# A change to a kernel

A Trainium2 kernel in Tile. Each change is traced through the code before it is run; then its result is given, and at the end why.

## The inputs

From the reference program:

~~~python
D_MODEL = 1024
BATCH = 1
SEQ = 512
DEPTH = 2
N_MIXERS = 2
N_POOL_LAYERS = (DEPTH + 1) // 2
N_ATTN_LAYERS = DEPTH // 2
ALPHA = (2.0 * DEPTH) ** 0.25
BETA = (8.0 * DEPTH) ** -0.25
LN_EPS = 1e-5
POOL_WINDOWS = (2, 4, 8, 16)
N_GROUPS = len(POOL_WINDOWS)
GROUP_W = D_MODEL // N_GROUPS
HEAD_DIM = 64
N_HEADS = D_MODEL // (2 * HEAD_DIM)
V_DIM = 2 * HEAD_DIM
D_ATTN = N_HEADS * V_DIM
Q_BLOCK = 128
NUM_BUCKETS = 32
MAX_EXACT = NUM_BUCKETS // 2
MAX_DISTANCE = 128
D_FF = ((int(math.ceil(8 * D_MODEL / 3)) + 255) // 256) * 256
kernel_name = "hybrid_pool_diffattn_deepnorm"
_drawn_inputs = setup_inputs
def setup_inputs(seed: int = 0) -> dict:
    key = jax.random.key(seed)
    ks = jax.random.split(key, 20)
    f32 = jnp.float32
    nrm = lambda k, s: jax.random.normal(k, s, f32)
    x = nrm(ks[0], (BATCH, SEQ, D_MODEL))
    pool_w = nrm(ks[1], (N_POOL_LAYERS, N_GROUPS, GROUP_W, GROUP_W)) * (GROUP_W ** -0.5) * BETA
    pool_scale = 1.0 + 0.02 * nrm(ks[2], (N_POOL_LAYERS, D_MODEL))
    w_qk = nrm(ks[3], (N_ATTN_LAYERS, D_MODEL, 2 * D_ATTN)) * (D_MODEL ** -0.5)
    w_v = nrm(ks[4], (N_ATTN_LAYERS, D_MODEL, D_ATTN)) * (D_MODEL ** -0.5) * BETA
    w_qkv = jnp.concatenate([w_qk, w_v], axis=-1)
    w_o = nrm(ks[5], (N_ATTN_LAYERS, D_ATTN, D_MODEL)) * (D_ATTN ** -0.5) * BETA
    lam_p = 0.1 * nrm(ks[6], (N_ATTN_LAYERS, 4, HEAD_DIM))
    subln_g = 1.0 + 0.02 * nrm(ks[7], (N_ATTN_LAYERS, V_DIM))
    rel_table = 0.5 * nrm(ks[8], (NUM_BUCKETS, N_HEADS))
    w_gate = nrm(ks[9], (DEPTH, D_MODEL, D_FF)) * (D_MODEL ** -0.5) * BETA
    w_up = nrm(ks[10], (DEPTH, D_MODEL, D_FF)) * (D_MODEL ** -0.5) * BETA
    w_down = nrm(ks[11], (DEPTH, D_FF, D_MODEL)) * (D_FF ** -0.5) * BETA
    ln_mix_g = 1.0 + 0.02 * nrm(ks[12], (DEPTH, D_MODEL))
    ln_mix_b = 0.02 * nrm(ks[13], (DEPTH, D_MODEL))
    ln_ffn_g = 1.0 + 0.02 * nrm(ks[14], (DEPTH, D_MODEL))
    ln_ffn_b = 0.02 * nrm(ks[15], (DEPTH, D_MODEL))
    return {"x": x, "pool_w": pool_w, "pool_scale": pool_scale, "w_qkv": w_qkv, "w_o": w_o,
            "lam_p": lam_p, "subln_g": subln_g, "rel_table": rel_table, "w_gate": w_gate,
            "w_up": w_up, "w_down": w_down, "ln_mix_g": ln_mix_g, "ln_mix_b": ln_mix_b,
            "ln_ffn_g": ln_ffn_g, "ln_ffn_b": ln_ffn_b}
def setup_inputs(seed=0):
    import zlib
    import numpy as np
    out = dict(_drawn_inputs(seed))
    spreads = {}
    factors = {'pool_scale': 8.0, 'subln_g': 8.0}
    for name, (base, spread) in spreads.items():
        noise = np.random.default_rng([zlib.crc32(name.encode()), seed]).standard_normal(out[name].shape)
        drawn = base * np.exp(spread * noise) if base else spread * noise
        out[name] = __import__('jax').numpy.asarray(drawn.astype(out[name].dtype))
    for name, factor in factors.items():
        out[name] = (out[name] * factor).astype(out[name].dtype)
    return out
~~~

## The kernel

This version passes the check below. Parts that the changes do not touch are left out, as marked.

~~~python
import math
from contextlib import ExitStack
import ml_dtypes
import numpy as np
import concourse.bass as bass
import concourse.tile as tile
from concourse import mybir
from concourse._compat import with_exitstack
from concourse.masks import make_identity
F32 = mybir.dt.float32
F32R = mybir.dt.float32r
BF16 = mybir.dt.bfloat16
AF = mybir.ActivationFunctionType
ALU = mybir.AluOpType
P = 128
S = 512
D = 1024
FF = 2816
DEPTH = 2
KB = D // P
SB = S // P
FB = FF // P
# ... lines 23 to 25 left out
GW = D // 4
# ... lines 27 to 35 left out
BAND = 144
OFF = [0, 128, 384, 768]
AOFF = [896, 256, 640, 0]
AW = 1408
NSC = 1280
WBUFS = 6
RAWS = 5
# ... lines 43 to 49 stand in the diff
@with_exitstack
def trunk(ctx, tc, x, wall, pscale, lam_p, subln, table, lng, lnb, band, first, onehot, out):
    nc = tc.nc
    keep = ctx.enter_context(tc.tile_pool(name="keep", bufs=1))
    ps = ctx.enter_context(tc.tile_pool(name="ps", bufs=8, space=bass.MemoryType.PSUM))
    dram = ctx.enter_context(tc.tile_pool(name="dram", bufs=1, space=bass.MemoryType.DRAM))
    def bank(name):
        return ps.tile([P, 512], F32, tag="bank", name=name)
    xt = keep.tile([P, 2, 2, KB, 256], F32R, name="xt")
    def region(name):
        return keep.tile([P, 8192], F32R, tag="region", name=name)
# ... lines 61 to 70 left out
            c = slice(d * 512, (d + 1) * 512)
            nc.sync.dma_start(out=res[:, s, c], in_=x[s * P : (s + 1) * P, c])
    parts = {}
    raws = {}
    fetched = [0]
    divided = [0]
    attn = 2 + 3 * FB
    vrow = {c: attn + 2 * c for c in range(4)}
# ... lines 79 to 86 stand in the diff
        + list(range(qrow + 4, qrow + 2 * HEADS))
    )
    rows_of_wall = [0, 1] + rows_of_ffn(0, 2)
    attn = len(rows_of_wall)
    rows_of_wall += order_of_rows + list(range(qrow + 2 * HEADS, qrow + 3 * HEADS))
    rows_of_wall += rows_of_ffn(1, qrow + 3 * HEADS)
    total = len(rows_of_wall)
    added = {attn + 6 + r: vrow[1] + r for r in range(2)}
    by_dma = {attn + c for c in (9, *range(12, 24))}
    def fetch(upto):
        while fetched[0] < min(upto, total):
            c = fetched[0]
            raws[c] = keep.tile([P, 1024], F32, tag="raw", name=f"raw{c}", bufs=RAWS)
            nc.sync.dma_start(out=raws[c], in_=wall[rows_of_wall[c]])
            if c in added:
                nc.gpsimd.dma_start(out=raws[c], in_=wall[added[c]], accum_op=ALU.add)
            fetched[0] += 1
    def split(dst_h, dst_l, src, scale=1.0, low=None):
        if scale != 1.0:
            nc.scalar.mul(dst_h, src, scale)
            nc.vector.scalar_tensor_tensor(
                dst_l, src, scale, dst_h.bitcast(F32), op0=ALU.mult, op1=ALU.subtract
            )
        else:
            nc.scalar.copy(dst_h, src)
            (low or nc.vector).tensor_tensor(dst_l, src, dst_h.bitcast(F32), op=ALU.subtract)
    def ready(upto, low=None):
        while divided[0] < min(upto, total):
# ... lines 115 to 118 left out
            if c in by_dma:
                nc.scalar.copy(h, raw)
                nc.scalar.mul(l, raw, -1.0)
                nc.gpsimd.dma_start(
                    out=l, in_=wall[rows_of_wall[c]].bitcast(F32R), accum_op=ALU.add
                )
            else:
                split(h, l, raw, low=low)
# ... lines 127 to 153 left out
        gb = keep.tile([P, 2, D], F32, tag="gb", name=f"gb{n}")
# ... lines 155 to 157 left out
    def residual(s, d, acc, scale=ALPHA):
        z = res[:, s, d * 512 : (d + 1) * 512]
        nc.vector.scalar_tensor_tensor(z, z, scale, acc, op0=ALU.mult, op1=ALU.add)
    stats = {}
    def stat(n, s, d):
        if (n, s) not in stats:
            stats[n, s] = keep.tile([P, 2, 6], F32, tag="st", name=f"st{n}_{s}", bufs=4)
        nc.vector.bn_stats(stats[n, s][:, d, :], res[:, s, d * 512 : (d + 1) * 512])
    scales = {}
    def spread_of(n, s):
        mv = keep.tile([P, 2], F32, tag="mv", name=f"mv{n}_{s}", bufs=2)
        nc.vector.bn_aggr(mv, stats.pop((n, s)))
        rs = keep.tile([P, 1], F32, tag="rs", name=f"rs{n}_{s}", bufs=2)
        nc.vector.tensor_scalar(rs, mv[:, 1:2], scalar1=EPS, scalar2=None, op0=ALU.add)
        nc.gpsimd.tensor_tensor(rs, rs, mhalf, op=ALU.pow)
        scales[n, s] = (mv, rs)
    def norm(n, s, done=None):
# ... lines 175 to 183 left out
        gb = gbs[n]
# ... lines 185 to 189 left out
        for c in halves:
            nc.vector.scalar_tensor_tensor(
                z[:, c], z[:, c], rs, gb[:, 1, c], op0=ALU.mult, op1=ALU.add
            )
            done(s, c)
    def affine(n, s):
        z = res[:, s, :]
        gb = gbs[n]
        nc.vector.tensor_tensor(z, z, gb[:, 0, :], op=ALU.mult)
        nc.vector.tensor_tensor(z, z, gb[:, 1, :], op=ALU.add)
    turns = {}
    def transposed(n, s):
        turns[n, s] = [bank(f"pt{n}_{s}_{i}") for i in range(2)]
# ... lines 203 to 208 left out
    def turned(n, s, kept=None):
        for i, pt in enumerate(turns.pop((n, s))):
            if kept:
                y = kept[i][:, :, s % 2 * P : (s % 2 + 1) * P]
            else:
                y = keep.tile([P, 4, P], F32, tag="y", name=f"y{n}_{s}_{i}", bufs=2)
# ... lines 215 to 224 left out
            split(*(xt[:, s // 2, j, 4 * i : 4 * i + 4, o : o + P] for j in range(2)), y)
    def turned_apart(n, s):
        o = (s % 2) * P
        pts = turns.pop((n, s))
        ys = [
            keep.tile([P, 4, P], F32, tag="y", name=f"y{n}_{s}_{i}", bufs=2) for i in range(2)
# ... lines 231 to 237 left out
        def in_full(i):
            for k in range(4):
                a, bias, scale = affine_of(i, k)
                nc.vector.tensor_scalar(
                    ys[i][:, k, :], a, scalar1=scale, scalar2=bias, op0=ALU.mult, op1=ALU.add
# ... lines 243 to 247 left out
        nc.scalar.copy(hs[1], ys[1])
# ... lines 249 to 258 left out
    def tall_step(step):
        if step == 0:
            talls.append(keep.tile([P, 2, D], F32, tag="gb", name="tall"))
            nc.sync.dma_start(out=talls[0], in_=two_rows(0))
        else:
            nc.gpsimd.dma_start(out=talls[0], in_=two_rows(step), accum_op=ALU.add)
    lines = dram.tile([HEADS, LINE], F32, name="lines")
    ctx.enter_context(tc.manual_schedule())
    with tc.tile_pool(name="pool", bufs=1) as pp:
# ... lines 268 to 298 left out
        def split_x(s, d, low=None):
            c = slice(d * 512, (d + 1) * 512)
            split(xnh[:, s, c], xnl[:, s, c], res[:, s, c], low=low)
# ... lines 302 to 305 left out
        warm = bank("warm")
# ... lines 307 to 311 left out
        split(fh[:16, :, 0:16], fl[:16, :, 0:16], d0)
        split_x(0, 1)
        split(sch, scl, scrow)
        split_x(1, 0)
        nc.scalar.copy(bh[:, :, P : P + BAND], bnd)
# ... lines 317 to 328 left out
        def pool_weights(c):
            h, l = weight_pair(f"pw{c}") if c else first_pair
            split(h, l, raws.pop(c))
            pw.append((h, l))
# ... lines 333 to 336 left out
        made = {(0, g): bank(f"pool0_{g}") for g in range(4)}
        def spread():
            for c in range(2):
                scb.append(bank(f"sc{c}"))
# ... lines 341 to 343 left out
        def low(t, ks):
            parts = ((xnh, fh), (xnh, fl), (xnl, fh)) if t == 0 else ((xnh, bh), (xnl, bh))
            for d in range(2):
                for e, (a, b) in enumerate(parts):
# ... lines 348 to 363 left out
        def split_pooled(half, *groups):
            for g in groups:
                c = slice(half * 256, (half + 1) * 256)
                split(
# ... lines 368 to 372 left out
        def mixed(s, *ds):
            if s not in mixes:
                mixes[s] = [bank(f"mix{s}_{d}") for d in range(2)]
            acc = mixes[s]
            for g in [2 * d + i for d in ds for i in range(2)]:
                h, l = pw[g // 2]
                o = acc[g // 2][:, (g % 2) * GW : (g % 2 + 1) * GW]
                for k in range(2):
                    kk = 2 * g + k
                    c0 = (g % 2) * 512 + k * GW
                    mm3(
                        o,
                        (ph[:, kk, s * P : (s + 1) * P], pl[:, kk, s * P : (s + 1) * P]),
                        (h[:, c0 : c0 + GW], l[:, c0 : c0 + GW]),
# ... lines 387 to 398 left out
        for g in range(4):
            made[1, g] = bank(f"pool1_{g}")
# ... lines 401 to 425 left out
        line = pp.tile([HEADS, LINE], F32, name="line")
        far = pp.tile([HEADS, 1], F32, name="far")
        nc.gpsimd.memset(line[:, NEAR:], 0.0)
        split(tbh, tbl, tb)
        nc.scalar.copy(ohr, oh_)
# ... lines 431 to 433 left out
        lines_bank = bank("lines")
# ... lines 435 to 455 left out
        nc.scalar.copy(far, lines_bank[:HEADS, NEAR - 1 :])
        nc.scalar.activation(
            line[:, :NEAR], lines_bank[:HEADS], AF.Identity, bias=far, scale=-1.0
        )
        nc.scalar.dma_start(out=lines, in_=line)
        load_gb(0)
    base = [2]
    ROWS = [slice(k, k + n) for k, n in PAIRS]
    def ffn(layer, late):
# ... lines 465 to 472 stand in the diff
            hid = fp.tile([P, FB, S], F32, name=f"hid{layer}")
            xs = region(f"xs{layer}").rearrange("p (m i k t) -> p m i k t", m=4, i=2, k=4)
            order = [k + j * HALF for k in range(HALF) for j in range(2)]
            tsum = dram.tile([4, len(PAIRS), P, 1024], F32, name=f"tsum{layer}")
            ssum = dram.tile([P, 2, 2, HALF, 256], F32, name=f"ssum{layer}")
            def block(i, b):
                if PAIRS[i][1] == 2:
                    return wall[down + 4 * i + b]
                return wall[down + 20 + b // 2][:, (b % 2) * 512 : (b % 2 + 1) * 512]
# ... lines 482 to 485 left out
            def fetch_item(j):
                p, i = items[j]
                w = 512 * PAIRS[i][1]
                t = keep.tile([P, 1024], F32, tag="raw", name=f"r{layer}_{j}", bufs=RAWS)[:, :w]
                src = {"P1": 0, "P2": 2, "Q3": 3}
                if p in src:
                    nc.sync.dma_start(out=t, in_=block(i, src[p]))
                else:
                    m = {"Q5": 0, "P6": 3, "P7": 1, "Q4": 2}[p]
                    nc.sync.dma_start(out=t, in_=tsum[m, i, :, :w])
                drops[j] = t
            def refill():
                while held[0] < RAWS:
                    if fetched[0] < c1:
# ... lines 500 to 506 left out
            chunks, number, steps = [], {}, []
            def step(kind, j):
                if kind == "cast" and steps and steps[-1][0] == "low":
                    steps.insert(len(steps) - 1, (kind, j))
                else:
                    steps.append((kind, j))
            def plain_chunk(key, c):
                number[key] = len(chunks)
                chunks.append((c, ()))
# ... lines 516 to 533 stand in the diff
                    chunks.append(todo[m])
                if not begun:
                    step("cast", number[k, 0, "pair"])
                order_of = (
                    "sum 1, cast 1, sum 4, cast 3, cast 4, low 1, sum 2, cast 2, low 2, low 4, "
                    "low 3, sum 6, cast 6, low 6"
                    if begun else
                    "low 0, sum 1, cast 1, sum 4, cast 3, cast 4, low 1, sum 2, cast 2, low 3, "
                    "low 2, sum 6, cast 5, cast 6, low 4, low 5, low 6"
                )
                for w in order_of.split(", "):
                    steps.append((w[:-2], number[k, int(w[-1]), "pair"]))
            uses = {}
            for kind, j in steps:
                c, pair = chunks[j]
                for d in pair if kind == "sum" else (c,):
                    uses[d] = (kind, j)
            halves = {j: parts[c0 + j] for j in range(divided[0] - c0)}
            finished = set(halves)
            while steps and steps[0][1] in finished:
                steps.pop(0)
            steps = [w for w in steps if w[1] not in finished]
            def advance(upto, strict=False):
                upto = min(upto, len(chunks))
                while not all(j in finished for j in range(upto)):
                    kind, j = steps.pop(1 if strict and steps[0][1] >= upto else 0)
                    c, pair = chunks[j]
                    refill()
                    t = raws[c]
                    if kind == "sum":
                        tt(t, raws[pair[0]], raws[pair[1]], op=ALU.add)
                    elif kind == "cast":
                        halves[j] = weight_pair(f"g{layer}_{j}")
                        nc.scalar.copy(halves[j][0], t)
                    else:
                        h, l = halves[j]
                        tt(l, t, h.bitcast(F32), op=ALU.subtract)
                        finished.add(j)
                    for d in set((c,) + pair):
                        if uses[d] == (kind, j):
                            raws.pop(d)
                            held[0] -= 1
            def ahead(upto):
                advance(upto)
                if upto > len(chunks):
                    prepare(upto - len(chunks), upto - len(chunks))
            def product(acc, j, lo, hi, apart=None):
                h, l = halves[j]
                if apart:
                    for i, (w, e, ks) in enumerate(apart):
                        for k in ks:
                            nc.tensor.matmul(
                                wide(acc, lo, hi), (h, l)[w][:, k * P : (k + 1) * P],
                                x_at(k, lo, hi)[e], start=i == 0 and k == ks[0],
                                stop=i == len(apart) - 1 and k == ks[-1],
                            )
                    return
                for k in range(KB):
                    mm3(
                        wide(acc, lo, hi),
                        (h[:, k * P : (k + 1) * P], l[:, k * P : (k + 1) * P]),
                        x_at(k, lo, hi),
                        k == 0,
                        k == KB - 1,
                    )
            def gated(f, pg, pu):
                sg = keep.tile([P, S], F32, tag="y", name=f"sg{layer}_{f}", bufs=2)
                nc.scalar.activation(sg, pg, AF.Silu)
                tt(hid[:, f, :], sg, pu, op=ALU.mult)
            def quarter(a, i, b):
                return xt[:, a, i, 4 * b : 4 * b + 4, :]
            def spare(row):
                return hid[:, row : row + 2, :].rearrange("p r (a t) -> p (r a) t", a=2)
            def sums_of_x():
                r0, r1, r2, r3 = spare(4), spare(15), spare(6), spare(17)
                def whole(t, a, b):
                    tt(t, quarter(a, 0, b).bitcast(F32), quarter(a, 1, b).bitcast(F32), op=ALU.add)
                def high(m, t):
                    nc.scalar.copy(xs[:, m, 0], t)
                def low(m, t):
                    tt(xs[:, m, 1], t, xs[:, m, 0].bitcast(F32), op=ALU.subtract)
                whole(r2, 0, 0)
                yield
                whole(r3, 0, 1)
                yield
                whole(r0, 1, 0)
                whole(r1, 1, 1)
                yield
                tt(r1, r0, r1, op=ALU.subtract)
                high(0, r1)
                tt(r0, r2, r0, op=ALU.subtract)
                high(2, r0)
                yield
                tt(r2, r1, r2, op=ALU.subtract)
                high(1, r2)
                low(0, r1)
                yield
                tt(r3, r3, r2, op=ALU.add)
                high(3, r3)
                low(1, r2)
                yield
                low(2, r0)
                yield
                low(3, r3)
                yield
            terms = {}
            rows_of = hid.rearrange("p (j k) t -> p j k t", j=2)
            def term_slice(k):
                return slice(k % 2 * 512, (k % 2 + 1) * 512)
            def load_terms(k):
                if k < HALF - 1:
                    c = down + 4 * (k // 2)
                    src = wall[c : c + 4][:, :, term_slice(k)].rearrange("(j r) p t -> p j r t", j=2)
                else:
                    src = wall[down + 20 : down + 22].rearrange("j p (r t) -> p j r t", r=2)
                if k == 1:
                    t = rows_of[:, :, 4:6, :]
                elif k % 2 == 0 and k < HALF - 1:
                    t = rows_of[:, :, 9:11, :]
                else:
                    t = keep.tile([P, 2, 2, 512], F32, tag="gb", name=f"b{layer}_{k}")
                for j in range(2):
                    nc.gpsimd.dma_start(out=t[:, j], in_=src[:, j])
                nc.gpsimd.dma_start(out=t[:, 0], in_=src[:, :, 1], accum_op=ALU.add)
                terms[k] = t
            def sum_terms(k):
                t = terms.pop(k)
                tt(t[:, 1, 1], t[:, 0, 0], t[:, 1, 1], op=ALU.add)
                tt(t[:, 1, 0], t[:, 1, 1], t[:, 1, 0], op=ALU.add)
# ... lines 663 to 671 left out
            behind = []
            def weight_sums():
                g = sum_terms(summed_rows[0])
                summed_rows[0] += 1
                next(g)
                behind.append(g)
            def sum_hidden(k):
                first, second = hid[:, k, :256], hid[:, k, 256:]
                a12, a22 = hid[:, k + HALF, :256], hid[:, k + HALF, 256:]
                u = fp.tile([P, 2, 256], F32, tag="u", name=f"u{layer}_{k}", bufs=1)
                v = fp.tile([P, 2, 2, 256], F32R, tag="v", name=f"v{layer}_{k}", bufs=1)
                tt(u[:, 0, :], first, second, op=ALU.subtract)
                tt(second, second, a22, op=ALU.subtract)
                tt(u[:, 1, :], a12, first, op=ALU.subtract)
                tt(u[:, 1, :], u[:, 1, :], second, op=ALU.add)
                yield
                nc.scalar.copy(v[:, :, 0, :], u)
                yield
                tt(v[:, :, 1, :], u, v[:, :, 0, :].bitcast(F32), op=ALU.subtract)
                yield
                nc.scalar.dma_start(out=ssum[:, :, :, k, :], in_=v.bitcast(F32))
            def catch_up():
                for g in list(behind):
                    if next(g, g) is g:
                        behind.remove(g)
            def split_item(j):
                w = 512 * PAIRS[items[j][1]][1]
                h, l = (t[:, :w] for t in weight_pair(f"d{layer}_{j}"))
                split(h, l, drops.pop(j))
                made[j] = (h, l)
            def left(j):
# ... lines 703 to 706 left out
                if p in ("P7", "Q3"):
                    nc.gpsimd.dma_start(out=t.bitcast(F32), in_=ssum[:, 0 if p == "P7" else 1, :, r, :])
                else:
                    q = slice(r.start + HALF, r.stop + HALF)
                    src = {
                        "P1": hid[:, r, :256], "Q5": hid[:, r, 256:], "P6": hid[:, r, :256],
                        "P2": hid[:, q, :256], "Q4": hid[:, q, 256:],
                    }[p]
                    if p == "P6":
                        tt(src, hid[:, r, 256:], src, op=ALU.subtract)
                    split(t[:, 0], t[:, 1], src)
                made[j] += (t[:, 0], t[:, 1])
            def prepare(upto, lefts):
                while prepared[0] < min(upto, len(items)):
# ... lines 721 to 724 left out
                while prepared[1] < min(lefts, len(items)):
                    left(prepared[1])
                    prepared[1] += 1
            accs = [(bank(f"g{layer}_{f}"), bank(f"u{layer}_{f}")) for f in range(early)]
            load_terms(0)
            load_terms(1)
            sums = sums_of_x()
            def both(t):
                return t.rearrange("p (f t) -> p f t", f=2)
            def half_product(acc, j, left, start, stop, high_first=False):
                h, l = halves[j]
                xh, xl = left
                terms_of = ((h, xh), (h, xl), (l, xh))
                places = [(f, kk) for f in range(2) for kk in range(4)]
                if high_first:
                    todo = [(f, kk, w, x) for w, x in terms_of for f, kk in places]
                else:
                    todo = [(f, kk, w, x) for f, kk in places for w, x in terms_of]
                for i, (f, kk, w, x) in enumerate(todo):
                    c = slice((4 * f + kk) * P, (4 * f + kk + 1) * P)
                    nc.tensor.matmul(
                        acc[:, f * 256 : (f + 1) * 256], w[:, c], x[:, kk, :],
                        start=start and i == 0,
                        stop=stop and i == len(todo) - 1,
                        skip_group_check=True,
                    )
            lefts = {
                "P1": [quarter(0, i, 0) for i in range(2)],
                "P2": [quarter(0, i, 1) for i in range(2)],
                "Q4": [quarter(1, i, 1) for i in range(2)],
            }
            for m, p in enumerate(("Q5", "P6", "P7", "Q3")):
                lefts[p] = [xs[:, m, i] for i in range(2)]
            ks = [range(4 * b, 4 * b + 4) for b in range(2)]
            by_part = [(0, 0, range(KB)), (0, 1, range(KB)), (1, 0, range(KB))]
# ... lines 760 to 767 stand in the diff
                        way = None
                        if layer == 0 and not lo:
                            way = by_part if f or i else by_half
                        elif layer == 0 and f == i == 0:
                            way = halved
                        product(accs[f][i], number[f, i], lo, lo + 256, way)
                        if not lo and (f, i) in late:
                            late[f, i]()
                        if not lo:
                            advance(ready_first, True)
                    if lo:
                        advance(2 * f + 8)
                        gated(order[f], *accs[f])
                        affine(n - 1, f)
                        catch_up()
                        weight_sums()
# ... lines 784 to 804 stand in the diff
                    catch_up()
# ... lines 806 to 812 stand in the diff
                if f % 2:
# ... lines 814 to 828 stand in the diff
                    j = number[k, GATE.index(p), "pair"]
                    half_product(
                        acc, j, lefts[p], p in ("P1", "Q5"), p in ("Q4", "Q3", "P2")
                    )
                    acc = both(acc)
                    if p == "P1":
                        nc.scalar.copy(both(bankB), acc)
                    elif p == "Q5":
                        nc.scalar.copy(second, acc)
                    elif p == "P6":
                        nc.scalar.copy(first, acc)
                    elif p == "Q3":
                        tt(first, acc, first, op=ALU.subtract)
                    elif p == "P7":
                        tt(second, second, acc, op=ALU.subtract)
                    elif p == "P2":
                        g0 = tile_of(0)
                    else:
                        g1 = tile_of(1)
                        nc.scalar.activation(both(g1), acc, AF.Silu)
                    ahead(j + (5 if begun and p in ("P6", "Q5") else 6))
                    catch_up()
                    if p == "P2":
                        nc.scalar.activation(both(g0), acc, AF.Silu)
                    elif p == "Q4":
                        tt(first, both(g0), first, op=ALU.mult)
# ... lines 855 to 861 stand in the diff
                    strassen(f // 2)
                    f += 2
                else:
                    plain(f)
                    f += 1
            if final:
                load_gb(n)
            while behind:
                catch_up()
            fetched[0] = divided[0] = c1 + FB
            def store(s, c):
                nc.sync.dma_start(out=out[s * P : (s + 1) * P, c], in_=res[:, s, c])
            def add_to(s, d, acc, scale=1.0, op=ALU.add):
                z = res[:, s, d * 512 : (d + 1) * 512]
                nc.vector.scalar_tensor_tensor(z, z, scale, acc, op0=ALU.mult, op1=op)
            def multiply(j, accs, which):
                p, i = items[j]
                wh, wl, h, l = made[j]
                first = p in ("P1", "Q5", "P2") and i == 0
                last = i == len(PAIRS) - 1
                m = PAIRS[i][1]
                for s in which:
                    for k in range(m):
                        r = slice(s * P, (s + 1) * P)
                        c = slice(k * 512, (k + 1) * 512)
                        for e, (x, y) in enumerate(((h, wh), (h, wl), (l, wh))):
# ... lines 888 to 894 left out
            banks = {}
            done = store if final else None
            for p in DOWN:
                j0 = DOWN.index(p) * len(PAIRS)
                if p in ("P2", "Q4") and not final:
                    tall_step(0 if p == "P2" else 1)
                if p in ("P1", "Q5", "P2"):
                    banks[p] = [bank(f"{p}_{layer}_{s}") for s in range(2)]
                accs = banks[{"P1": "P1", "Q5": "Q5", "Q3": "Q5", "P2": "P2"}.get(p, "P1")]
                together = len(PAIRS) - (tail if p == "Q4" else 0)
                for i in range(together):
                    j = j0 + i
                    prepare(j + 5, j + 4)
                    if p == "Q4":
                        if i == together - 1:
                            prepare(len(items), len(items))
                            ready(c1 + FB + 2)
# ... lines 912 to 919 left out
                for s in range(2):
                    if p == "P1":
                        add_to(s, 0, accs[s], ALPHA)
                    elif p == "Q5":
                        add_to(2 + s, 1, accs[s], ALPHA)
                    elif p == "P6":
                        add_to(s, 1, accs[s], ALPHA, op=ALU.subtract)
                    elif p == "Q3":
# ... lines 928 to 932 left out
                    elif p == "P2":
                        add_to(s, 0, accs[s])
                        stat(n, s, 0)
                    elif p == "Q4":
# ... lines 937 to 953 left out
                        if not final:
                            if s == 0:
                                turn(n, 1)
                            ready(c1 + FB + 3 + s)
            base[0] = c1 + FB
    def attention():
        n = 2
        with tc.tile_pool(name="attn", bufs=1) as ap:
# ... lines 962 to 975 left out
            nc.gpsimd.dma_start(out=short, in_=two_rows(2), accum_op=ALU.add)
# ... lines 977 to 982 left out
            r0, r1, r2, r3 = (quarter_tile(t, f"r{t}") for t in ("p0", "p1", "ah", "al"))
            def scalars():
                lj = ap.tile([P, HD], F32, name="lj")
                le = ap.tile([P, 2], F32, name="le")
                for i in range(2):
                    nc.vector.tensor_tensor_reduce(
                        out=lj, in0=lp[:, 2 * i, :], in1=lp[:, 2 * i + 1, :], op0=ALU.mult,
                        op1=ALU.add, scale=1.0, scalar=0.0, accum_out=le[:, i : i + 1],
# ... lines 991 to 993 left out
                nc.vector.tensor_scalar(
                    nlam, le[:, 1:2], scalar1=le[:, 0:1], scalar2=-LAMBDA_INIT,
                    op0=ALU.subtract, op1=ALU.add,
# ... lines 997 to 1002 left out
            sums = region_of_heads.rearrange("p (m i k t) -> p m i k t", m=4, i=2, k=4)
            lefts = {
                "P1": xt[:, 0, :, :4], "P2": xt[:, 0, :, 4:], "Q4": xt[:, 1, :, 4:],
                "P6": sums[:, 0], "Q5": sums[:, 1], "Q3": sums[:, 2], "P7": sums[:, 3],
# ... lines 1007 to 1011 left out
            def take(count):
                c = where[0]
                where[0] += count
                return [weights(c + i) for i in range(count)]
            vs, qk, soft, outs, mid, biases, maps = {}, {}, {}, {}, {}, {}, {}
            def values(p, r, accs, w):
                wh, wl = w
                xh, xl = (lefts[p][:, i] for i in range(2))
                for s in range(2):
                    t = slice(s * P, (s + 1) * P)
                    for q in range(2):
                        kk = 2 * r + q
                        c = slice(q * 512, (q + 1) * 512)
                        for e, (a, b) in enumerate(((xh, wh), (xh, wl), (xl, wh))):
                            nc.tensor.matmul(
                                accs[s], a[:, kk, t], b[:, c],
                                start=p in ("P1", "Q5", "P2") and kk + e == 0,
                                stop=p in ("Q4", "Q3", "P2") and (kk, e) == (3, 2),
# ... lines 1030 to 1033 left out
            def split_values(h):
                vh = ap.tile([P, SB, P], F32R, tag="vh", name=f"vh{h}")
                vl = ap.tile([P, SB, P], F32R, tag="vl", name=f"vl{h}")
                split(vh, vl, vals[:, :, h * P : (h + 1) * P])
                vs[h] = (vh, vl)
            def query(acc, w):
                wh, wl = w
                for k in range(KB):
                    mm3(
                        wide(acc, 0, S),
                        (wh[:, k * P : (k + 1) * P], wl[:, k * P : (k + 1) * P]),
                        x_at(k, 0, S),
# ... lines 1046 to 1048 left out
            def split_query(h, nm, acc):
                if h == 0:
                    tags = (("sqh", F32R), ("sql", F32R)) if nm == "q" else (("sq", F32), ("rso", F32))
                    hh, ll = (ap.tile([P, S], d, tag=t, name=f"{nm}{t}") for t, d in tags)
# ... lines 1053 to 1056 left out
                split(hh, ll, acc, -(HD**-0.5) if nm == "q" else 1.0)
                qk[h, nm] = (hh, ll)
            def load_bias(h):
                t = ap.tile([P, S], F32, tag="bias", name=f"bias{h}", bufs=2)
                row = lines[h : h + 1, :]
                nc.sync.dma_start(
                    out=t,
                    in_=bass.AP(
                        tensor=row.tensor,
                        offset=row.offset + 1,
                        ap=[[1, P], [1, S]],
# ... lines 1068 to 1070 left out
            def start_scores(h):
                soft[h] = [ap.tile([P, NSC], F32, tag=f"p{c}", name=f"p{c}_{h}") for c in range(2)]
# ... lines 1073 to 1095 left out
            def softmax(h, q):
                mn, sm, _ = mid[h]
# ... lines 1098 to 1110 left out
            def combine(h, q):
                _, sm, w1 = mid[h]
# ... lines 1113 to 1137 left out
            def mix(h):
                vh, vl = vs.pop(h)
                acc = bank(f"o{h}")
                for k in range(SB):
                    w0 = max((SB - k) * P, 256)
                    mm3(
                        acc[:, S - w0 :],
# ... lines 1145 to 1149 left out
                sq = ap.tile([P, S], F32, tag="sq", name=f"sq{h}")
                sh = ap.tile([P, S], F32R, tag="sqh", name=f"sqh{h}")
                sl = ap.tile([P, S], F32R, tag="sql", name=f"sql{h}")
                nc.scalar.activation(sq, acc, AF.Square)
                split(sh, sl, sq, low=nc.gpsimd if h < HEADS - 1 else None)
                outs[h] = (acc, sh, sl)
            def root(h):
                acc, sh, sl = outs[h]
                ss = bank(f"ss{h}")
                nc.tensor.matmul(ss, ones, sh, start=True, stop=False)
                nc.tensor.matmul(ss, ones, sl, start=False, stop=True)
                rs = ap.tile([P, S], F32, tag="rso", name=f"rso{h}")
# ... lines 1162 to 1164 left out
            def scaled(h):
# ... lines 1166 to 1168 left out
                split(oh, ol, rs)
                outs[h] = (oh, ol)
            def gather(part, s, ws, between=lambda: None):
                acc = [bank(f"wo{part}_{s}_{d}") for d in range(2)]
# ... lines 1173 to 1185 left out
            def whole_x(t, a, b):
                nc.vector.tensor_tensor(
                    t, xt[:, a, 0, 4 * b : 4 * b + 4].bitcast(F32),
                    xt[:, a, 1, 4 * b : 4 * b + 4].bitcast(F32), op=ALU.add,
                )
            def high(m, t):
                nc.scalar.copy(sums[:, m, 0], t)
            def low(m, t):
                nc.vector.tensor_tensor(
                    sums[:, m, 1], t, sums[:, m, 0].bitcast(F32), op=ALU.subtract
# ... lines 1196 to 1198 left out
            def pair_of(name, raw):
                h, l = weight_pair(name)
                split(h, l, raw)
# ... lines 1202 to 1204 left out
            va = [bank(f"va{s}") for s in range(2)]
            w = take(2)
            for r in range(2):
                values("P1", r, va, w[r])
            flipped(1, 2, (r0, r1))
            whole_x(r2, 0, 0)
            flip(1, 3)
            ready(where[0] + 3)
            vb = [bank(f"vb{s}") for s in range(2)]
            w = take(2)
            for r in range(2):
                values("P2", r, vb, w[r])
            whole_x(r3, 0, 1)
            flipped(1, 3, (r0, r1))
            ready(where[0] + 2)
            combined(r1, r0, r1, ALU.subtract)
            combined(r0, r2, r0, ALU.subtract)
            combined(r2, r1, r2, ALU.subtract)
            accs = [bank(f"{nm}0") for nm in "qk"]
            w = take(2)
            query(accs[0], w[0])
            high(3, r0)
            high(0, r2)
            for s in range(2):
                nc.scalar.copy(part(0, 0, s), vb[s])
            low(3, r0)
            low(0, r2)
            wide6 = [pair_of(f"vt{r}", tall[:, r]) for r in range(2)]
            nc.gpsimd.dma_start(out=tall, in_=two_rows(3), accum_op=ALU.add)
            for s in range(2):
                combined(part(0, 0, s), va[s], part(0, 0, s), ALU.add)
# ... lines 1236 to 1238 left out
            for r in range(2):
                values("P6", r, va, wide6[r])
            split_query(0, "k", accs[1])
            for s in range(2):
                nc.scalar.copy(part(0, 1, s), va[s])
            combined(r3, r3, r2, ALU.add)
            high(1, r1)
            high(2, r3)
            for r in range(2):
                values("P7", r, va, wide7[r])
            low(1, r1)
            wide4 = [pair_of(f"vu{r}", tall[:, r]) for r in range(2)]
            for s in range(2):
                nc.scalar.copy(part(1, 1, s), va[s])
            low(2, r3)
# ... lines 1254 to 1257 left out
            vc = [bank(f"vc{s}") for s in range(2)]
            w = take(2)
            for s in range(2):
                nc.scalar.copy(part(1, 0, s), va[s])
            ready(where[0] + 2)
            for r in range(2):
                values("Q5", r, vc, w[r])
# ... lines 1265 to 1268 left out
            for h in range(HEADS):
# ... lines 1270 to 1281 left out
                if h > 0:
                    accs = [bank(f"{nm}{h}") for nm in "qk"]
# ... lines 1284 to 1294 left out
                    if h == 1:
                        w = take(2)
                        for r in range(2):
                            values("Q3", r, vc, w[r])
# ... lines 1299 to 1343 left out
                    stat(n, s, d)
                spread_of(n, s)
                if s > 0:
                    turn(n, s - 1)
                norm(n, s)
                ready(where[0] + (min(s + 1, WBUFS - 4) if s < 3 else 4))
# ... lines 1350 to 1358 stand in the diff
    large = MAX_EXACT + (
        np.log(nf / np.float32(MAX_EXACT)) / np.float32(math.log(MAX_DISTANCE / MAX_EXACT))
        * np.float32(NUM_BUCKETS - MAX_EXACT)
    ).astype(np.int32)
    return np.where(nn < MAX_EXACT, nn, np.minimum(large, NUM_BUCKETS - 1))
def constants():
# ... lines 1365 to 1368 left out
    for g, w in enumerate(WINDOWS):
# ... lines 1370 to 1379 left out
def layout(w):
# ... lines 1381 to 1385 left out
    pieces.append(pw.reshape(2, 2, 2, P, GW).transpose(0, 3, 1, 2, 4).reshape(2, P, 1024))
    def ffn(layer):
        g = cols(w["w_gate"][layer], P)
        u = cols(w["w_up"][layer], P)
        for k in range(HALF):
            f = [k, k + HALF]
            if k in SPLIT:
                halves = [m[f][:, :, h : h + 4] for m, h in ((g, 0), (u, 0), (u, 4), (g, 4))]
                pieces.append(np.stack(halves).transpose(0, 2, 1, 3, 4).reshape(4, P, 1024))
            else:
                pieces.append(np.stack([g[f], u[f]], 1).reshape(4, P, 1024))
        d = w["w_down"][layer].reshape(2, HALF, P, 2, 512)
        for k, n in PAIRS:
            q = d[:, k : k + n].transpose(0, 3, 2, 1, 4)
            if n == 2:
                pieces.append(q.reshape(4, P, 1024))
            else:
                pieces.append(q.reshape(2, 2, P, 512).transpose(0, 2, 1, 3).reshape(2, P, 1024))
    ffn(0)
# ... lines 1405 to 1408 left out
    for b, kh in ((0, 0), (1, 0), (1, 1), (0, 1)):
        pieces.append(v[b, kh].reshape(2, P, 1024))
    for h in range(HEADS):
        pieces.append(np.stack([q[h], k[h]]))
    pieces.append(w["w_o"][0].reshape(HEADS, P, D))
    ffn(1)
    return np.ascontiguousarray(np.concatenate(pieces, 0))
def kernel(**inputs):
# ... lines 1417 to 1440 left out
    args = [
        nc.dram_tensor(n, a.shape, mybir.dt.from_np(a.dtype), kind="ExternalInput").ap()
        for n, a in arrays.items()
    ]
    args.append(nc.dram_tensor("out", (S, D), F32, kind="ExternalOutput").ap())
# ... lines 1446 to 1448 left out
    return r.results[0]["out"].reshape(1, S, D)
~~~

## The check

Each version is built for the chip and then run in the instruction-level simulator with its race detector on. The run must end, and the outputs must be finite and agree with the reference within bounds. A version can fail by a data race, a semaphore race, a deadlock, NaN or inf, wrong values, a read of memory that it has not written, or a refusal by the build. The simulator fills memory that was never written with NaN and refuses most reads of bytes that still belong to an earlier tile. Tile gives a tile its slot at its first write; tiles of one tag take their slots in the order in which the code first writes them, while other ready work may be reordered; a deadlock over slots is found when the kernel is built.

## Change 1, to the kernel above

~~~diff
--- before.py
+++ after.py
@@ -43,7 +43,8 @@
 HALF = FB // 2
 DOWN = ("P1", "Q5", "P6", "Q3", "P7", "P2", "Q4")
 SPLIT = (3, 4, 5, 6, 7, 8, 9, 10)
-EARLY = (2, 1)
+EARLY = (1, 0)
+PRE = SPLIT[:2]
 GATE = ("P1", "Q5", "P6", "Q3", "P7", "P2", "Q4")
 BEGUN = ("P6", "Q5", "P7", "Q3", "Q4")
 PAIRS = [(0, 2), (2, 2), (4, 2), (6, 2), (8, 2), (10, 1)]
@@ -79,8 +80,9 @@
     qrow = attn + 8
     def rows_of_ffn(layer, c):
         g = list(range(c, c + 2 * FB))
-        e, pair = 2 * EARLY[layer], c + 4 * SPLIT[0]
-        return g[:e] + [pair, pair + 3] + g[e:] + list(range(c + 2 * FB, c + 3 * FB))
+        e = 2 * EARLY[layer]
+        pre = [c + 4 * k + i for k in PRE for i in (0, 3)]
+        return g[:e] + pre + g[e:] + list(range(c + 2 * FB, c + 3 * FB))
     order_of_rows = (
         [vrow[0], vrow[0] + 1, vrow[3], vrow[3] + 1, qrow, qrow + 1, vrow[0], vrow[0] + 1]
         + [qrow + 2, qrow + 3, vrow[2], vrow[2] + 1]
@@ -465,8 +467,8 @@
         n = 2 * layer + 1
         final = n == 2 * DEPTH - 1
         c0 = base[0]
-        c1 = c0 + 2 * FB + 2
-        down = rows_of_wall[c0] + 2 * FB
+        c1 = c0 + 2 * FB + 2 * len(PRE)
+        down = min(rows_of_wall[c0:c1]) + 2 * FB
         early = EARLY[layer]
         tt = nc.vector.tensor_tensor
         with tc.tile_pool(name=f"ffn{layer}", bufs=1) as fp:
@@ -516,18 +518,19 @@
                 step("cast", number[key])
                 step("low", number[key])
             def row(c):
-                return c0 + c + (2 if c >= 2 * early else 0)
+                return c0 + c + (2 * len(PRE) if c >= 2 * early else 0)
             for f in range(2 * SPLIT[0]):
+                if f == early:
+                    for i, k in enumerate(PRE):
+                        plain_chunk((k, 0, "pair"), c0 + 2 * early + 2 * i)
+                        plain_chunk((k, 5, "pair"), c0 + 2 * early + 2 * i + 1)
                 for i in range(2):
                     plain_chunk((f, i), row(2 * f + i))
-                if f == early - 1:
-                    plain_chunk((SPLIT[0], 0, "pair"), c0 + 2 * early)
-                    plain_chunk((SPLIT[0], 5, "pair"), c0 + 2 * early + 1)
             for k in SPLIT:
                 c = [row(4 * k + i) for i in range(4)]
                 todo = [(c[0], ()), (c[0], (c[0], c[1])), (c[0], (c[0], c[2])), (c[2], ())]
                 todo += [(c[1], (c[1], c[2])), (c[3], ()), (c[0], (c[0], c[3]))]
-                begun = k == SPLIT[0]
+                begun = k in PRE
                 for p in BEGUN if begun else GATE:
                     m = GATE.index(p)
                     number[k, m, "pair"] = len(chunks)
@@ -760,8 +763,9 @@
             by_half = [(0, 0, ks[0]), (1, 0, ks[0]), (0, 0, ks[1]), (1, 0, ks[1])]
             by_half += [(0, 1, ks[1]), (0, 1, ks[0])]
             halved = [(w, e, ks[b]) for b in range(2) for w, e in ((0, 0), (1, 0), (0, 1))]
-            g3 = fp.tile([P, S], F32, name=f"g3_{layer}")
-            ready_first = 2 * early + 2
+            pre_g = {k: fp.tile([P, S], F32, name=f"g{layer}_{k}") for k in PRE}
+            pre_a = {}
+            ready_first = 2 * early + 2 * len(PRE) + (early == 0)
             for lo in (0, 256):
                 for f in range(early):
                     for i in range(2):
@@ -784,21 +788,26 @@
                         if f == 1:
                             behind.append(sum_hidden(0))
                 if not lo:
-                    bankA, bankB = bank(f"A{layer}_{SPLIT[0]}"), bank(f"B{layer}")
-                    half_product(bankA, number[SPLIT[0], 0, "pair"], lefts["P1"], True, False, True)
-                    if "P1" in late:
-                        late["P1"]()
-                    nc.scalar.copy(both(g3), both(bankA))
-                    next(sums)
-                    half_product(bankB, number[SPLIT[0], 5, "pair"], lefts["P2"], True, True)
-                    tt(both(g3), both(bankB), both(g3), op=ALU.add)
-                    next(sums)
+                    for k in PRE:
+                        pre_a[k], b = bank(f"A{layer}_{k}"), bank(f"B{layer}_{k}")
+                        g = both(pre_g[k])
+                        half_product(pre_a[k], number[k, 0, "pair"], lefts["P1"], True, False, True)
+                        advance(ready_first, True)
+                        if (k, "P1") in late:
+                            late[k, "P1"]()
+                        nc.scalar.copy(g, both(pre_a[k]))
+                        half_product(b, number[k, 5, "pair"], lefts["P2"], True, True, True)
+                        if (k, "P2") in late:
+                            late[k, "P2"]()
+                        tt(g, both(b), g, op=ALU.add)
+                        next(sums)
+                    bankB = b
             def plain(f):
                 k = f // 2
                 j = number[f, 0]
                 a = (bank(f"g{layer}_{f}"), bank(f"u{layer}_{f}"))
                 for i in range(2):
-                    product(a[i], j + i, 0, S)
+                    product(a[i], j + i, 0, S, by_part if f == i == 0 else None)
                     ahead(j + i + 5)
                     if f >= 3:
                         next(sums, None)
@@ -806,7 +815,7 @@
                 gated(order[f], *a)
                 if f < SB:
                     affine(n - 1, f)
-                if f % 2:
+                if f % 2 or f == 0:
                     weight_sums()
                 if f == 3:
                     load_terms(3)
@@ -814,15 +823,15 @@
                     behind.append(sum_hidden(k))
             def strassen(k):
                 names = {"P1": "A", "P6": "A", "P7": "A", "Q4": "A", "Q5": "C", "Q3": "C", "P2": "B"}
-                begun = k == SPLIT[0]
-                banks = {"A": bankA if begun else bank(f"A{layer}_{k}"), "C": bank(f"C{layer}_{k}")}
+                begun = k in PRE
+                banks = {"A": pre_a[k] if begun else bank(f"A{layer}_{k}"), "C": bank(f"C{layer}_{k}")}
                 banks["B"] = bankB
                 rows = hid[:, k : k + HALF + 1 : HALF, :]
                 first, second = rows[:, :, :256], rows[:, :, 256:]
                 def tile_of(i):
                     return keep.tile([P, S], F32, tag="y", name=f"sg{layer}_{k}_{i}", bufs=2)
                 if begun:
-                    g0 = g3
+                    g0 = pre_g[k]
                     nc.scalar.activation(g0, g0, AF.Silu)
                 for p in BEGUN if begun else GATE:
                     acc = banks[names[p]]
@@ -855,7 +864,10 @@
                         tt(second, both(g1), second, op=ALU.mult)
                 if k < HALF - 1:
                     weight_sums()
-                behind.append(sum_hidden(k))
+                if not begun:
+                    behind.append(sum_hidden(k))
+                if k - 3 in PRE:
+                    behind.append(sum_hidden(k - 3))
             f = early
             while f < FB:
                 if f // 2 in SPLIT:
@@ -1350,9 +1362,9 @@
             base[0] = where[0]
     def later(n, s):
         return lambda: turn(n, s)
-    ffn(0, {(1, 0): later(0, 2), "P1": later(0, 3)})
+    ffn(0, {(PRE[0], "P1"): later(0, 2), (PRE[0], "P2"): later(0, 3)})
     attention()
-    ffn(1, {(0, 1): later(2, 3)})
+    ffn(1, {(PRE[0], "P2"): later(2, 3)})
 def buckets(rel):
     nn = np.maximum(rel, 0)
     nf = np.maximum(nn, 1).astype(np.float32)
~~~

### Trace

**1. Hunks in order.**
- Constants: `EARLY` becomes (1, 0) and `PRE` = (3, 4).
- `rows_of_ffn`: four pre-rows, c+12, c+15, c+16 and c+19, follow the first 2·early rows.
- `c1`, `down`: 48 gate rows per layer, with the base taken by `min`.
- Chunk table: four pre chunks, and `begun` holds for k=3 and k=4. This touches tags `raw` (5) and the weight pairs (6).
- `g3` becomes two `pre_g` tiles; `ready_first` is 6 in layer 0 and 5 in layer 1.
- Pre block: banks A3, B3, A4, B4, with `late` keys changed.
- `plain`: `by_part` at f=0, and `weight_sums` also at f=0.
- `strassen`: A comes from `pre_a`, and g0 from `pre_g`.
- End of `strassen`: `sum_hidden` of 3 and 4 is postponed. This touches tags `u` and `v`, bufs=1.
- Calls: new `late` dictionaries.

**2. Rows.** Layer 0 has c0=2. The slice `rows_of_wall[2:50]` holds all 44 gate rows plus four repeats, its minimum is 2, and `down`=46 as before. In layer 1 the first entry would be c+12, and `min` restores c. Each ffn takes 44+4+22=70 entries, and `base` = c1+FB = 72 equals the second `attn`. Rows c+12 and c+15 are pieces 0 and 3 of the split block, the gate halves h=0 and h=4, matching P1 and P2 (`GATE` index 5). Rows c+16 and c+19 do the same for k=4. Indices agree.

**3. First chunks.** Layer 0: (0,0)=0, (0,1)=1, pre=2..5, and plain f=1..5 is 6..15. `advance(6, True)` skips the cast of 6, so six pairs are live. Chunks 0 and 1 are still needed at lo=256; cast 6 comes only in `advance(8)` after that product. Casts 6, 7, 8 then take places of 0 to 5, all consumed. Layer 1: the last `ready(where[0] + 4)` divides chunks 0..3, exactly the pre chunks, and `advance(5, True)` adds chunk 4. This holds.

**4. Is PSUM state right in the pre block?** A3 and A4 are separate banks. P1 starts each, and P6 later accumulates without start. `bankB` is B4: its first matmul clears the bits, and the f=0 and f=1 halves set all 512 columns. A later `nc.scalar.copy(both(bankB), acc)` followed by P2 without start therefore adds onto copied data whose bits are set. The high-first order changes only the order of additions. A3, A4 and B4 plus two plain banks leave three of eight free.

**5. Terms and sums of x.** Term 1 occupies hid rows 4, 5, 15, 16, the same bytes as r0 and r1. The pre block advances `sums` twice (r2, r3), and the third advance comes at f=3. `sum_terms(1)` is called at f=1. Calls to `weight_sums`: layer 0 has 1+3+7=11, layer 1 has 4+7=11, for k=0..10. The counts and the order match the rows to be summed. The `late` turns 2 and 3 precede every use of xt half 1, and the pre products read only half 0.

**6. Do `pre_g` tiles fit, and have they own slots?** They have distinct names and no tag, and growth is 2048 bytes per partition. The code writes an explicit tag wherever sharing is wanted, so a slot each is likely. The keep total cannot be formed because declarations are left out.

**7. Do six weight pairs cover two begun blocks in a row?** For k=3: P6=16, Q5=17, P7=18, Q3=19, Q4=20. For k=4: P6=21, Q5=22, P7=23, Q3=24, Q4=25. After P6 of k=3, `ahead(21)` finishes chunks through 20. After Q5, `ahead(17 + 5)` demands chunk 21. Its steps in order are sum 22, cast 22, sum 23, cast 24, cast 23, low 22, sum 21, cast 21, low 21. Still unread are 18, 19 and 20. With 22, 24, 23 and 21 that makes seven pairs for six slots. Previously chunk j+4 here was k=4's plain P1, needing about one cast. Cast 21 must wait for the P7 product, which the code issues later. That product runs on TensorE, while the waiting cast is on ScalarE. P7 needs only chunk 18, already divided, and bank A, already copied. Queues alone could get through; an allocation strictly in program order could not. It is a serious suspicion, not a closed cycle across queues.

**8. Two `sum_hidden` generators at once?** At the end of k=6, `not begun` appends `sum_hidden(6)`, and `k - 3 in PRE` appends `sum_hidden(3)`. The next `catch_up()`, in strassen(7), walks `list(behind)` and gives each one `next`.
- Generator 6, first part: `tt(u[:, 0, :], first, second, ...)` writes u6.
- Generator 3, first part, same call: writes u3, also tag `u`, `bufs=1`.

u6 is still to be read by `nc.scalar.copy(v[:, :, 0, :], u)` and by the VectorE `tt(v[:, :, 1, :], u, ...)`, issued two catch-ups later. So u3's first write waits for a release that depends on a VectorE instruction behind it in the same queue. The Trainium skill gives VectorE as a strict FIFO, so no queue progress breaks this.

**9. Can anything space them out?** The loop in `catch_up` has no guard, and `while behind: catch_up()` also steps all entries together. In the printed old strassen code only one `sum_hidden` generator is appended per block, and the seven catch-ups of the next non-begun block drain its four parts. `tc.manual_schedule()` is entered before all of this, so the written order appears to be kept. Only free reordering would pull v6's work ahead of u3. The same pattern recurs at k=7 with 7 and 4. The `v` tag repeats it: v3's first write precedes the DMA that reads v6.

**10. Data of the postponed sums.** Rows 3, 14 and 4, 15 are written by strassen(3) and (4) before k=6, and no later block writes them. The values would be right; only the slots fail.

**11. Weighing.** Rows, banks, bits, terms and x sums hold. The weight demand of seven pairs at Q5 of k=3 is met first and may already block a program-order allocation. The single `u` slot wanted by two interleaved generators forms a cycle inside VectorE's own queue. Both lead to the same kind of failure. The forecast is a slot deadlock found at build. The remaining doubt is how much reordering the schedule permits.

Verdict before the run: it deadlocks (chance of passing: 20 in 100).

### Result

The version deadlocked.

~~~text
DeadlockException: Deadlock detected!
Tile u0_3_2089 (needed by I-2091, InstTensorTensor from kernel.py::686) is waiting for a slot of tag 'u' of pool 'ffn0' (bufs=1); all of that tag's slots are held by u0_6_2083.
Tile raw42_2153 (needed by I-2154, InstDMACopy from kernel.py::102) is waiting for a slot of tag 'raw' of pool 'keep' (bufs=5); all of that tag's slots are held by raw34_1673, raw38_1908, raw39_1980, raw40_2074, raw41_2120.
Tile b0_10_2569 (needed by I-2570, InstDMACopy from kernel.py::659) is waiting for a slot of tag 'gb' of pool 'keep' (bufs=1); all of that tag's slots are held by b0_9_2079.
If the tiles on a line above must be live at the same time, raise bufs= for their tag or give some of them another tag.
  line 1458, in kernel: with tile.TileContext(nc) as tc:
~~~

## Trying a fix

Step 8 found it: `u0_3_2089`, wanted by I-2091, finds the one slot of `u` held by `u0_6_2083`, whose later read sits behind it on VectorE. The `raw` and `gb` lines likely follow. One chained generator keeps the postponement; step 9's pair 7 and 4 is mended too.

~~~diff
--- before.py
+++ after.py
@@ -866,7 +866,6 @@
                     weight_sums()
                 if not begun:
-                    behind.append(sum_hidden(k))
-                if k - 3 in PRE:
-                    behind.append(sum_hidden(k - 3))
+                    due = [k, k - 3] if k - 3 in PRE else [k]
+                    behind.append(part for r in due for part in sum_hidden(r))
             f = early
             while f < FB:
~~~

The fourth advance issues the DMA of row 6 and then writes `u` of row 3, after every read of row 6's `u`; `v` follows in the same order. Two chained sums need seven advances, exactly the seven `catch_up` calls of strassen(7) or strassen(8), so none overlaps the next. No space is added. The seven-pair demand of step 7 did not show in the message. Layer 1, races and left-out lines remain the risk. Chance of passing: 77 in 100.

The patched version passed the check.

The run confirms that the chained sums build and pass every part of the check; the patched version was not run on a chip. The patch cures the fault. It gives up the overlap of the two sums: row 3 starts at the fourth catch-up, three after the one that starts row 6, and row 4 likewise after row 7. The repair for 7 and 4 was not run alone. That seven pairs do not block is now shown for this build.

## Why change 1 failed

Step 8 holds. When a tag has one slot and `tc.manual_schedule()` keeps the written order, the earlier tile's last read must come before the later tile's first write in any queue that carries both. Before the change, each non-begun block appended one `sum_hidden`, and the seven catch-ups of the next drained its four parts.

On a chip. The build stops while the instructions are being ordered, so no program exists and nothing reaches a chip.

On a chip. The build stops while the instructions are being ordered, so no program exists and nothing reaches a chip.

The trace in hindsight. The forecast was right, and step 8 decided it.

Step 11 is false in "Both lead to the same kind of failure": the patched version keeps the demand for seven weight pairs and passes. Step 7's count of seven against six holds; its open doubt is settled, since `ahead(17 + 5)` needed no change.

Step 6 is right that the total of `keep` cannot be formed, but it names the wrong pool: `pre_g` comes from `fp.tile`. Its "a slot each is likely" was a guess, and the pass agrees with it. Step 3's layer 1 start leans partly on left-out lines. Step 9's recurrence at k=7, and the `v` overlap, did not show on their own in a run; the chain removes both.

To carry over. When a change postpones a generator that writes a `bufs=1` tile into a list whose entries are stepped together, count the steps until the earlier entry's last read of that tile. Under `tc.manual_schedule()`, where one engine's queue carries both, the later entry's first write must come after that read; where they are on different engines, nothing that the read needs may stand behind the waiting write.
